# A change to a kernel

A Trainium2 kernel in raw Bass for eight cores. Each change is traced through the code before it is run; then its result is given, and at the end why.

## The inputs

From the reference program:

~~~python
D_MODEL = 2048
BATCH = 16
SEQ = 2048
DEPTH = 1
HEAD_DIM = 128
ATTN_PATTERNS = ((128, 1), (512, 4), (2048, 16))
N_GROUPS = len(ATTN_PATTERNS)
HEADS_PER_GROUP = 4
ATTN_QKV = N_GROUPS * HEADS_PER_GROUP * HEAD_DIM
ATTN_OUT = HEADS_PER_GROUP * HEAD_DIM
BLK = 128
CONV_WIDTH = 1024
CONV_K = 3
MEM_LEN = 256
MEM_HEADS = 4
MEM_HEAD_DIM = 256
MEM_W = MEM_HEADS * MEM_HEAD_DIM
N_BRANCH = 3
EPS = 1e-6
SPLIT_SIZES = (ATTN_QKV, ATTN_QKV, ATTN_QKV, ATTN_OUT,
               CONV_WIDTH, CONV_WIDTH, CONV_WIDTH, CONV_WIDTH,
               MEM_W, MEM_W, N_BRANCH * D_MODEL)
IN_COLS = int(sum(SPLIT_SIZES))
SPLIT_IDX = [int(i) for i in np.cumsum(SPLIT_SIZES)[:-1]]
kernel_name = "hybrid_dilated_attn_shortconv_memory_gated_merge"
def setup_inputs(seed: int = 0) -> dict:
    key = jax.random.key(seed)
    ks = jax.random.split(key, 16)
    f32 = jnp.float32
    def w(k, shape, fan_in):
        return jax.random.normal(k, shape, f32) * (fan_in ** -0.5)
    def gain(k, shape):
        return 1.0 + 0.02 * jax.random.normal(k, shape, f32)
    return {
        "x": jax.random.normal(ks[0], (BATCH, SEQ, D_MODEL), f32),
        "mem": jax.random.normal(ks[1], (BATCH, MEM_LEN, D_MODEL), f32),
        "norm_g": gain(ks[2], (D_MODEL,)),
        "mem_norm_g": gain(ks[3], (D_MODEL,)),
        "w_in": w(ks[4], (D_MODEL, IN_COLS), D_MODEL),
        "attn_q_norm": gain(ks[5], (N_GROUPS, HEAD_DIM)),
        "attn_k_norm": gain(ks[6], (N_GROUPS, HEAD_DIM)),
        "conv_w": w(ks[7], (CONV_K, CONV_WIDTH), CONV_K),
        "mem_w_kv": w(ks[8], (D_MODEL, 2 * MEM_W), D_MODEL),
        "mem_q_norm": gain(ks[9], (MEM_HEAD_DIM,)),
        "mem_k_norm": gain(ks[10], (MEM_HEAD_DIM,)),
        "w_br_attn": w(ks[11], (ATTN_OUT, D_MODEL), ATTN_OUT),
        "w_br_conv": w(ks[12], (CONV_WIDTH, D_MODEL), CONV_WIDTH),
        "w_br_mem": w(ks[13], (MEM_W, D_MODEL), MEM_W),
        "w_out": w(ks[14], (D_MODEL, D_MODEL), D_MODEL),
    }
~~~

## The kernel

This version passes the check below. Parts that the changes do not touch are left out, as marked.

~~~python
import contextlib
import numpy as np
import ml_dtypes
import concourse.bass as bass
import concourse.mybir as mybir
from concourse.bass_utils import run_bass_kernel_spmd
F32 = mybir.dt.float32
BF16 = mybir.dt.bfloat16
AF = mybir.ActivationFunctionType
ALU = mybir.AluOpType
S = 2048
D = 2048
# ... lines 13 to 15 left out
NW = 6
DEPTH = NW - 1
C_Q, C_K, C_V, C_ZA = 0, 1536, 3072, 4608
C_CB, C_CC, C_CV, C_CZ = 5120, 6144, 7168, 8192
C_MQ, C_MZ, C_G = 9216, 10240, 11264
# ... lines 21 to 35 left out
class Prog:
    ENGS = ("pe", "act", "dve", "pool", "sp")
    def __init__(self, dry):
        self.dry = dry
        self.ops = []
    def op(self, eng, fn, reads=(), writes=()):
        if self.dry:
            return
        o = _Op()
        o.eng, o.fn, o.reads, o.writes, o.is_dma = eng, fn, _parts(reads), _parts(writes), False
        o.token = None
        o.pre = None
        self.ops.append(o)
    def dma(self, eng, fn, chan, reads=(), writes=()):
        if self.dry:
            return
        o = _Op()
        o.eng, o.fn, o.reads, o.writes, o.is_dma = eng, fn, _parts(reads), _parts(writes), True
        n = chan.n
        chan.n += 1
        R = len(chan.sems)
        o.token = (chan.sems[n % R], 16 * (n // R + 1))
        o.pre = (chan.sems[n % R], 16 * (n // R)) if n >= R else None
        self.ops.append(o)
    def analyze(self, eng_sems, epoch=4096):
# ... lines 61 to 100 left out
        for o in self.ops:
            if o.need_sig and not o.is_dma:
                n = cnt[o.eng]
                cnt[o.eng] += 1
                sems = eng_sems[o.eng]
# ... lines 106 to 108 left out
    def emit(self, eng_name, eng):
        waited = {}
        for o in self.ops:
# ... lines 112 to 116 left out
            for sem, val in toks:
                k = id(sem)
                if waited.get(k, 0) < val:
                    eng.wait_ge(sem, val)
# ... lines 121 to 126 left out
def build(nseq=2, debug=False):
# ... lines 128 to 132 left out
    norm_g = din("norm_g", [D])
    mem_norm_g = din("mem_norm_g", [D])
    w_in = din("w_in", [D, INC])
    attn_q_norm = din("attn_q_norm", [3, 128])
    attn_k_norm = din("attn_k_norm", [3, 128])
    conv_w = din("conv_w", [3, 1024])
# ... lines 139 to 145 left out
    c_ident = din("c_ident", [128, 128], BF16)
# ... lines 147 to 154 left out
    ws = {
# ... lines 156 to 162 left out
    mts = nc.dram_tensor("mts", [4, 128, 16, 512], BF16, kind="Internal").ap()
# ... lines 164 to 170 left out
    }
    wnk = {"in": 16, "kv": 16, "ba": 4, "bc": 8, "bm": 8, "out": 16}
    es = contextlib.ExitStack()
    with es:
        def sb(name, shape, dt):
            return es.enter_context(nc.sbuf_tensor(name, list(shape), dt))
        hT = sb("hT", [128, 16, 2048], BF16)
        bo = sb("bo", [128, 20, 2048], BF16)
# ... lines 179 to 184 stand in the diff
        m2 = sb("m2", [128, 4, 512], BF16)
        gq = sb("gq", [128, 3], F32)
        gk = sb("gk", [128, 3], F32)
        gmq = sb("gmq", [128, 2], F32)
        gmk = sb("gmk", [128, 2], F32)
        cw = sb("cw", [128, 3, 8], F32)
        sml = sb("sml", [128, 16], F32)
        psb = [es.enter_context(nc.psum_tensor("ps%d" % i, [128, 512], F32)) for i in range(8)]
# ... lines 193 to 195 left out
        eng_sems["sp"] = []
        ch_w = _Chan([sem("c_w%d" % i) for i in range(NW)])
        ch_cv = _Chan([sem("c_cv%d" % i) for i in range(8)])
        ch_x = _Chan([sem("c_x%d" % i) for i in range(4)])
        ch_st = _Chan([sem("c_st%d" % i) for i in range(4)])
        ch_n = _Chan([sem("c_n%d" % i) for i in range(4)])
        ch_m = _Chan([sem("c_m%d" % i) for i in range(4)])
        ch_c = _Chan([sem("c_c%d" % i) for i in range(4)])
        def emit_all(P, plan):
            ps_idle = list(range(8))
            def ps_alloc():
                assert ps_idle, "all psum banks live"
                return ps_idle.pop(0)
            def ps_free(i):
                assert i not in ps_idle
                ps_idle.append(i)
            def PSB(i):
                return ("ps", i)
            def T(i):
                return tmp[:, i, :]
            def TB(i):
                return tmp[:, i, :].bitcast(BF16)
            def TK(i):
                return ("tmp", i)
            def BO(j, c=None):
                return ("bo", j) if c is None else ("bo", j, c)
            def mm(out, lhsT, rhs, start, stop, reads, writes):
                P.op("pe", lambda e: e.matmul(out, lhsT, rhs, start=start, stop=stop, skip_group_check=True),
                     reads, writes)
            def act(out, in_, func, reads, writes, scale=None, bias=None, accum_out=None):
                kw = {}
                if scale is not None:
                    kw["scale"] = scale
                if bias is not None:
                    kw["bias"] = bias
                if accum_out is not None:
                    kw["accum_out"] = accum_out
                P.op("act", lambda e: e.activation(out=out, in_=in_, func=func, **kw), reads, writes)
            def tt(eng, out, in0, in1, op, reads, writes):
                P.op(eng, lambda e: e.tensor_tensor(out=out, in0=in0, in1=in1, op=op), reads, writes)
            def stt(out, in0, scalar, in1, op0, op1, reads, writes):
                P.op("dve", lambda e: e.scalar_tensor_tensor(out=out, in0=in0, scalar=scalar, in1=in1,
                                                             op0=op0, op1=op1), reads, writes)
            def ts(eng, out, in0, scalar1, op0, reads, writes):
                P.op(eng, lambda e: e.tensor_scalar(out=out, in0=in0, scalar1=scalar1, scalar2=None, op0=op0),
                     reads, writes)
            def cp(eng, out, in_, reads, writes):
                if eng == "act":
                    P.op("act", lambda e: e.activation(out=out, in_=in_, func=AF.Copy), reads, writes)
                else:
                    P.op(eng, lambda e: e.tensor_copy(out=out, in_=in_), reads, writes)
            wst = {"req": [], "issued": 0, "consumed": 0, "conv": 0}
# ... lines 248 to 255 stand in the diff
                slot = n % NW
                off = 0
                for (name, j) in desc:
                    nk = wnk[name]
                    dst = wp[:, slot, off * 128:(off + nk) * 128].rearrange("p (k c) -> p k c", c=128)
                    src = ws[name][j]
                    P.dma("sp", lambda e, dst=dst, src=src: e.dma_start(out=dst, in_=src), ch_w,
                          reads=[("ws", name, j)], writes=[("w", slot)])
                    off += nk
            def w_prefetch(limit):
                w_convert_upto(limit + CONV_AHEAD - NW)
                while wst["issued"] < min(len(plan), limit):
                    w_issue(wst["issued"])
                    wst["issued"] += 1
            def wget_group(descs, hold=0):
                descs = [tuple(d) for d in descs]
                if P.dry:
                    wst["req"].extend(descs)
                    return [(None, None)] * len(descs)
                n0 = wst["consumed"]
                assert len(descs) <= NW
                for i, d in enumerate(descs):
                    assert plan[n0 + i] == d, (n0 + i, plan[n0 + i], d)
                w_convert_upto(n0 + CONV_AHEAD)
                while wst["issued"] < min(len(plan), n0 + NW - hold):
                    w_issue(wst["issued"])
                    wst["issued"] += 1
                wst["consumed"] += len(descs)
                out = []
                for i in range(len(descs)):
                    slot = (n0 + i) % NW
                    out.append((wp[:, slot, :].rearrange("p (k c) -> p k c", c=128), ("w", slot)))
                return out
# ... lines 289 to 320 stand in the diff
                chan = ch_n if eng == "pool" else ch_x
                def load(i):
                    src = tiles[i][0]
                    P.dma(eng, lambda e, s3=i % nx, src=src: e.dma_start(out=xs[s3], in_=src), chan, writes=xk[i % nx])
                def gain(i):
                    gvec = tiles[i][1]
                    if i == 0 or tiles[i - 1][1] is not gvec:
                        P.dma(eng, lambda e: e.dma_start(out=gb, in_=gvec.partition_broadcast(128)), chan, writes=gbk)
# ... lines 329 to 340 left out
                def turned(i):
                    s = i % 2
                    dstT, col, dst_keys = tiles[i][2:5]
                    for half in range(2):
                        b_ = ps_alloc()
                        pv = psb[b_][:].bitcast(BF16)
                        for q in range(8):
                            kc = half * 8 + q
                            o_ = pv[:, q * 128:(q + 1) * 128]
                            i_ = hb[s][:, kc * 128:(kc + 1) * 128]
                            P.op("pe", lambda e, o_=o_, i_=i_: e.transpose(o_, i_, ident[:]),
                                 hbk[s] + ["ident"], [PSB(b_)])
                        dst = dstT[:, half * 8:(half + 1) * 8, col:col + 128]
                        srcp = pv.rearrange("p (q t) -> p q t", t=128)
                        cp("act" if half == 0 else "dve", dst, srcp, [], [PSB(b_)] + dst_keys[half])
                        ps_free(b_)
                gain(0)
                for i in range(min(nx, nt)):
                    load(i)
                yield
# ... lines 361 to 366 stand in the diff
                        stats(i)
                        scaled(i)
# ... lines 369 to 379 stand in the diff
                for i, b_ in enumerate(banks):
                    act(sqv[:, i * 512:(i + 1) * 512], psb[b_][:], AF.Square, [], [PSB(b_), TK(t_sq)])
            def rms_b1(banks, t_sq):
                sqv = TB(t_sq)
                n = len(banks)
                sb_ = ps_alloc()
                for i in range(n):
                    mm(psb[sb_][:], ones[:], sqv[:, i * 512:(i + 1) * 512], i == 0, i == n - 1,
                       ["ones", TK(t_sq)], [PSB(sb_)])
                return sb_
            def rms_b2(banks, sb_, gains, outs, out_keys, ndim, t_r):
                act(T(t_r), psb[sb_][:], AF.Ln, [], [PSB(sb_), TK(t_r)], scale=1.0 / ndim, bias=EPS)
                ps_free(sb_)
# ... lines 393 to 404 left out
            def qk_chunk(wv, wk, c, gain, out, out_key):
                b_ = proj_fm(wv, wk, c)
                flush_pending()
                k = rr["n"] % 2
                rr["n"] += 1
                t_sq, t_r = (0, 1) if k == 0 else (5, 4)
                rms_a([b_], t_sq)
                def fin():
                    sb_ = rms_b1([b_], t_sq)
                    rms_b2([b_], sb_, [gain], [out], [out_key], 128, t_r)
                pend.append(fin)
            gains_keys = ["gq", "gk", "gmq", "gmk"]
            def silu_exp(zb, t):
                act(T(t), psb[zb][:], AF.Exp, [], [PSB(zb), TK(t)], scale=-1.0)
                act(T(t), T(t), AF.Ln, [], [TK(t)], bias=1.0)
                act(T(t), T(t), AF.Exp, [], [TK(t)], scale=-1.0)
# ... lines 421 to 440 stand in the diff
                        b_ = ps_alloc()
                        if not P.dry:
                            for kc in range(NKC):
                                mm(psb[b_][:, 0:256], wv[:, kc, :], mhT[:, kc, :], kc == 0, kc == NKC - 1,
                                   [wk] + MH, [PSB(b_)])
                        banks.append(b_)
                    if not P.dry:
# ... lines 448 to 451 left out
                        sb_ = ps_alloc()
                        for e in range(2):
                            mm(psb[sb_][:, 0:256], ones[:], sqv[:, e * 256:(e + 1) * 256], e == 0, e == 1,
                               ["ones", TK(0)], [PSB(sb_)])
                        act(T(1)[:, 0:256], psb[sb_][:, 0:256], AF.Ln, [], [PSB(sb_), TK(1)], scale=1.0 / 256, bias=EPS)
                        ps_free(sb_)
                        act(T(1)[:, 0:256], T(1)[:, 0:256], AF.Exp, [], [TK(1)], scale=-0.5)
                        for e in range(2):
                            stt(mkT[:, mh * 2 + e, :], psb[banks[e]][:, 0:256], gmk[:, e:e + 1], T(1)[:, 0:256],
# ... lines 461 to 467 stand in the diff
                        if P.dry:
                            continue
                        for mt in range(2):
                            for kc in range(NKC):
                                mm(psb[vb[mt]][:, q * 128:(q + 1) * 128], mhT[:, kc, mt * 128:(mt + 1) * 128],
                                   wv[:, kc, :], q == 0 and kc == 0, q == 3 and kc == NKC - 1,
                                   [wk] + MH, [PSB(vb[mt])])
                    for mt in range(2):
                        if not P.dry:
# ... lines 477 to 495 stand in the diff
                        d = DIL[g]
                        nbg_ = 16 // d
                        for jg in range(4):
                            b_ = ps_alloc()
                            for jj in range(4):
                                j = jg * 4 + jj
                                r, blk = j // nbg_, j % nbg_
                                st = blk * 128 * d + r
# ... lines 504 to 523 stand in the diff
                        jobs = []
                        for p_ in range(2):
                            tiles = []
                            for qi in range(2):
                                b = 4 * c + 2 * p_ + qi
                                oc = slice((b - 4 * c) * 128, (b - 4 * c + 1) * 128)
                                qa = qT[0][:, b * 128:(b + 1) * 128]
                                if b >= 1:
                                    tiles.append((2 * qi, kT[0][:, (b - 1) * 128:b * 128], qa, Vt[0][:, b - 1, :], oc, 0))
                                tiles.append((2 * qi + 1, kT[0][:, b * 128:(b + 1) * 128], qa, Vt[0][:, b, :], oc, 0))
                            jobs.append((tiles, m01[:], "m01", 128))
                        for p_ in range(2):
                            tiles = []
                            for qi in range(2):
                                r = 2 * p_ + qi
                                oc = slice(r, 512, 4)
                                qa = qT[1][:, c * 512 + r:(c + 1) * 512:4]
                                if c >= 1:
                                    kb = c - 1
                                    tiles.append((2 * qi, kT[1][:, kb * 512 + r:(kb + 1) * 512:4], qa,
                                                  Vt[1][:, r * 4 + kb, :], oc, 1))
                                tiles.append((2 * qi + 1, kT[1][:, c * 512 + r:(c + 1) * 512:4], qa,
                                              Vt[1][:, r * 4 + c, :], oc, 1))
                            jobs.append((tiles, m01[:], "m01", 128))
                        tiles = []
                        for r in range(16):
                            tiles.append((r, kT[2][:, r:2048:16], qT[2][:, c * 512 + r:(c + 1) * 512:16],
                                          Vt[2][:, r, :], slice(r, 512, 16), 2))
                        jobs.append((tiles, m2[:, c, :], "m2", 32))
# ... lines 553 to 574 stand in the diff
                        pv_ = TB(pslot)
                        for (slot, ka, qa, va, oc, g_) in tiles:
# ... lines 577 to 631 stand in the diff
                MP = [[("mT", 12), ("mT", 13)], [("mT", 14), ("mT", 15)]]
                def mem_q(u):
                    qb = []
                    for e in range(2):
                        qb.append(proj_fm(u["wq"][e][0], u["wq"][e][1], u["c"]))
                        act(sqt[:, e * 512:(e + 1) * 512], psb[qb[e]][:], AF.Square, [], [PSB(qb[e])] + MSQ)
                    u["qb"] = qb
                def mem_rms(u):
                    sb_ = ps_alloc()
                    for e in range(2):
                        mm(psb[sb_][:], ones[:], sqt[:, e * 512:(e + 1) * 512], e == 0, e == 1, ["ones"] + MSQ,
                           [PSB(sb_)])
                    rms_b2(u["qb"], sb_, [gmq[:, 0:1], gmq[:, 1:2]], [mqt[:, 0:512], mqt[:, 512:1024]],
                           [MMQ, MMQ], 256, 0)
                def mem_scores(u):
                    mh = u["mh"]
# ... lines 648 to 657 left out
                def mem_values(u):
                    mh = u["mh"]
# ... lines 660 to 672 left out
                def mem_gate(u):
                    mh, c = u["mh"], u["c"]
                    cs = slice(c * 512, (c + 1) * 512)
# ... lines 676 to 693 left out
                for mh in range(4):
                    wqs = wget_group([[("in", (C_MQ + mh * 256 + e * 128) // 128)] for e in range(2)],
                                     hold=2 if mh else 0)
# ... lines 697 to 699 left out
                    for c in range(4):
                        u = {"n": nun, "mh": mh, "c": c, "wq": wqs, "wz": wzs}
# ... lines 702 to 705 left out
                        mem_rms(u)
                        if prev is not None:
                            mem_gate(prev)
                        mem_scores(u)
                        prev = u
                if not P.dry:
                    mem_values(prev)
# ... lines 713 to 719 stand in the diff
                mT = Db[:].rearrange("p a b -> p (a b)").rearrange("p (k t) -> p k t", t=512)
                late = []
                def mt_store(dc, c):
                    r = (dc * 4 + c) % 16
                    P.dma("sp", lambda e, r=r, c=c, dc=dc: e.dma_start(out=mts[c][:, dc, :], in_=mT[:, r, :]),
                          ch_m, reads=[("mT", r)], writes=[("mts", c)])
                def mt_load(c):
                    P.dma("sp", lambda e, c=c: e.dma_start(out=bo[:, 0:16, c * 512:(c + 1) * 512], in_=mts[c]),
                          ch_m, reads=[("mts", c)], writes=[BO(j, c) for j in range(16)])
                for dc in range(16):
                    n0 = wst["consumed"]
                    wts = wget_group([[("in", (C_G + br * 2048 + dc * 128) // 128)] for br in range(3)]
# ... lines 732 to 735 left out
                    for c in range(4):
                        cs = slice(c * 512, (c + 1) * 512)
# ... lines 738 to 771 left out
                def xload(n):
                    nbk, t = groups[n]
                    P.dma("sp", lambda e, xs_=4 + n % 3, rows=slice(t * 128, (t + 1) * 128),
                          cols=slice(nbk * 512, (nbk + 1) * 512), si=si: e.dma_start(out=T(xs_), in_=x[si, rows, cols]),
                          ch_x, writes=[TK(4 + n % 3)])
# ... lines 777 to 816 left out
        plan = emit_all(Prog(dry=True), None)
        P = Prog(dry=False)
# ... lines 819 to 872 left out
~~~

## The check

Each version is built for the chip and then run in the instruction-level simulator with its race detector on. The run must end, and the outputs must be finite and agree with the reference within bounds. A version can fail by a data race, a semaphore race, a deadlock, NaN or inf, wrong values, a read of memory that it has not written, or a refusal by the build. The simulator fills memory that was never written with NaN and refuses most reads of bytes that still belong to an earlier tile. The race detector takes semaphore waits and drains, with what follows from them, as order. Queue order serves between TensorE's matmuls and transposes, except in the row-tile case below; on another engine it does not order a compute instruction's write after an earlier compute instruction's read, whatever the distance. It also counts as data races, when nothing orders them, two engines on one PSUM bank and 32-partition quadrant, reads included; two matmuls from different row tiles of one tiling mode into one bank and quadrant; and two Pool instructions in which different Q7 cores both read or both write the same 16 partitions, the cores being counted from each operand's start partition. A wait on an engine's compute instruction covers its earlier compute instructions. Most reads of SBUF or PSUM bytes last written under another tensor's name are refused, padding included.

## Change 1, to the kernel above

~~~diff
--- before.py
+++ after.py
@@ -179,6 +179,7 @@
         Db = sb("Db", [128, 4, 2048], BF16)
         wp = sb("wp", [128, NW, 2048], BF16)
         tmp = sb("tmp", [128, 7, 512], F32)
+        ub = sb("ub", [128, 2, 514], F32)
         ident = sb("ident", [128, 128], BF16)
         ones = sb("ones", [128, 128], BF16)
         m01 = sb("m01", [128, 512], BF16)
@@ -248,8 +249,10 @@
             CONV_AHEAD = 32
             def w_convert_upto(n):
                 while wst["conv"] < min(len(plan), n):
-                    for (name, j) in plan[wst["conv"]]:
-                        convert(name, j)
+                    k = wst["conv"]
+                    gate = [("hT", 1, min(3, (k - NW) // 2 + 1))] if k >= NW else []
+                    for (name, j) in plan[k]:
+                        convert(name, j, gate)
                     wst["conv"] += 1
             def w_issue(n):
                 desc = plan[n]
@@ -289,32 +292,35 @@
             def wget(*desc):
                 return wget_group([desc])[0]
             conv_done = set()
-            def convert(name, j):
+            def convert(name, j, gate):
                 if (name, j) in conv_done:
                     return
                 conv_done.add((name, j))
                 dst = ws[name][j]
                 src = wsrc[name][j]
-                P.dma("pool", lambda e: e.dma_start(out=dst, in_=src), ch_cv, writes=[("ws", name, j)])
-            if not P.dry:
+                P.dma("pool", lambda e: e.dma_start(out=dst, in_=src), ch_cv, reads=gate, writes=[("ws", name, j)])
+            def cdma(dst, src, key):
+                P.dma("sp", lambda e: e.dma_start(out=dst, in_=src, allow_slow_non_contiguous=True), ch_c, writes=[key])
+            def constants():
                 with nc.allow_non_contiguous_dma(reason="tiny const loads"):
-                    def cdma(dst, src, key):
-                        P.dma("sp", lambda e: e.dma_start(out=dst, in_=src, allow_slow_non_contiguous=True), ch_c, writes=[key])
-                    cdma(ident[:], c_ident, "ident")
+                    cdma(gq[:], attn_q_norm.rearrange("g e -> e g"), "gq")
+                    cdma(gk[:], attn_k_norm.rearrange("g e -> e g"), "gk")
                     cdma(m01[:], c_m01, "m01")
                     cdma(m2[:].rearrange("p a b -> p (a b)"), c_m2, "m2")
-                    cdma(gq[:], attn_q_norm.rearrange("g e -> e g"), "gq")
-                    cdma(gk[:], attn_k_norm.rearrange("g e -> e g"), "gk")
+                    cdma(cw[:], conv_w.rearrange("j (c p) -> p j c", p=128), "cw")
                     cdma(gmq[:], mem_q_norm.rearrange("(e p) -> p e", p=128), "gmq")
                     cdma(gmk[:], mem_k_norm.rearrange("(e p) -> p e", p=128), "gmk")
-                    cdma(cw[:], conv_w.rearrange("j (c p) -> p j c", p=128), "cw")
+            if not P.dry:
+                cdma(ident[:], c_ident, "ident")
                 P.op("dve", lambda e: e.memset(ones[:], 1.0), writes=["ones"])
-            def norm_transpose(tiles, xslots, eng):
+            def norm_transpose(tiles, xslots, eng, first):
                 nx = len(xslots)
                 xs = [bo[:, k:k + 2, :].rearrange("p a b -> p (a b)").bitcast(F32) for k in xslots]
                 xk = [[BO(k), BO(k + 1)] for k in xslots]
-                gb = tmp[:, 0:4, :].rearrange("p a b -> p (a b)")
-                gbk = [TK(k) for k in range(4)]
+                if first:
+                    gb, gbk = bo[:, 8:10, :].rearrange("p a b -> p (a b)").bitcast(F32), [BO(8), BO(9)]
+                else:
+                    gb, gbk = tmp[:, 0:4, :].rearrange("p a b -> p (a b)"), [TK(k) for k in range(4)]
                 hb = [Db[:, 0, :], Db[:, 1, :]]
                 hbk = [[("mT", k) for k in range(4)], [("mT", k) for k in range(4, 8)]]
                 nt = len(tiles)
@@ -361,6 +367,8 @@
                 for i in range(nt + 1):
                     if i >= 1:
                         turned(i - 1)
+                    if first:
+                        yield
                     if i < nt:
                         if i:
                             gain(i)
@@ -369,11 +377,13 @@
                         if i + nx < nt:
                             load(i + nx)
                     yield
+            def HT(*cs):
+                return [("hT", half, c) for half in range(2) for c in cs]
             def proj_fm(wv, wk, c):
                 b_ = ps_alloc()
                 for kc in range(NKC):
                     mm(psb[b_][:], wv[:, kc, :], hT[:, kc, c * 512:(c + 1) * 512], kc == 0, kc == NKC - 1,
-                       [wk, "hT.0", "hT.1"], [PSB(b_)])
+                       [wk] + HT(c), [PSB(b_)])
                 return b_
             def rms_a(banks, t_sq):
                 sqv = TB(t_sq)
@@ -421,20 +431,22 @@
             ykeys = []
             MK = [("mT", k) for k in range(4)]
             MV = [("mT", k) for k in range(4, 8)]
-            mhT = Db[:, 2:4, :].rearrange("p a b -> p (a b)").rearrange("p (k t) -> p k t", t=256)
-            MH = [("mT", k) for k in range(8, 16)]
+            def memrows(si):
+                if si == 0:
+                    return bo[:, 10:12, :].rearrange("p a b -> p (a b)").rearrange("p (k t) -> p k t", t=256), [BO(10), BO(11)]
+                return (Db[:, 2:4, :].rearrange("p a b -> p (a b)").rearrange("p (k t) -> p k t", t=256),
+                        [("mT", k) for k in range(8, 16)])
             def norms(si, xslots, eng):
-                tiles = [(x[si, i * 128:(i + 1) * 128, :], norm_g, hT, i * 128, [["hT.0"], ["hT.1"]])
+                mhT, MH = memrows(si)
+                tiles = [(x[si, i * 128:(i + 1) * 128, :], norm_g, hT, i * 128, [[("hT", 0, i // 4)], [("hT", 1, i // 4)]])
                          for i in range(16)]
                 tiles += [(mem[si, i * 128:(i + 1) * 128, :], mem_norm_g, mhT, i * 128, [MH, MH]) for i in range(2)]
-                return norm_transpose(tiles, xslots, eng)
+                return norm_transpose(tiles, xslots, eng, si == 0)
             for si in range(nseq):
-                if si == 0 and not P.dry:
-                    for _ in norms(0, (16, 18, 14, 12), "sp"):
-                        pass
                 mkT = Db[:, 0, :].rearrange("p (k t) -> p k t", t=256)
                 mv = Db[:, 1, :].rearrange("p (m c) -> p m c", c=1024)
-                for mh in range(4):
+                mhT, MH = memrows(si)
+                def mem_keys(mh):
                     banks = []
                     for e in range(2):
                         wv, wk = wget(("kv", mh * 2 + e))
@@ -461,7 +473,7 @@
                                 ALU.mult, ALU.mult, [TK(1), "gmk"], [PSB(banks[e])] + MK)
                     for b_ in banks:
                         ps_free(b_)
-                for nbg in range(2):
+                def mem_vals(nbg):
                     vb = [ps_alloc(), ps_alloc()]
                     for q in range(4):
                         wv, wk = wget(("kv", 8 + nbg * 4 + q))
@@ -477,19 +489,92 @@
                             cp("act" if mt == 0 else "dve", mv[:, mt, nbg * 512:(nbg + 1) * 512], psb[vb[mt]][:],
                                [], [PSB(vb[mt])] + MV)
                         ps_free(vb[mt])
+                if si:
+                    for mh in range(4):
+                        mem_keys(mh)
+                    mem_vals(0)
+                    mem_vals(1)
+                def convw(j):
+                    return wget_group([[("in", (cb_ + j * 128) // 128)] for cb_ in (C_CZ, C_CB, C_CC, C_CV)])
+                def conv_block(j, wts):
+                    (wZ, kZ), (wB, kB), (wC, kC), (wV, kV) = wts
+                    for c in range(4):
+                        u, uk = ub[:, c % 2, :], ("ub", c % 2)
+                        un, unk = ub[:, 1 - c % 2, :], ("ub", 1 - c % 2)
+                        if c == 0:
+                            P.op("pool", lambda e, u=u: e.memset(u[:, 0:2], 0.0), [], [uk])
+                        bZ = proj_fm(wZ, kZ, c)
+                        silu_exp(bZ, 3)
+                        tt("dve", T(3), psb[bZ][:], T(3), ALU.mult, [], [PSB(bZ), TK(3)])
+                        ps_free(bZ)
+                        yield
+                        bB = proj_fm(wB, kB, c)
+                        tt("dve", T(3), psb[bB][:], T(3), ALU.mult, [], [PSB(bB), TK(3)])
+                        ps_free(bB)
+                        yield
+                        bC = proj_fm(wC, kC, c)
+                        cp("act", u[:, 2:514], psb[bC][:], [], [PSB(bC), uk])
+                        ps_free(bC)
+                        yield
+                        bV = proj_fm(wV, kV, c)
+                        tt("dve", u[:, 2:514], psb[bV][:], u[:, 2:514], ALU.mult, [], [PSB(bV), uk])
+                        ps_free(bV)
+                        if c < 3:
+                            cp("pool", un[:, 0:2], u[:, 512:514], [uk], [unk])
+                        ts("pool", T(2), u[:, 2:514], cw[:, 0, j:j + 1], ALU.mult, [uk, "cw"], [TK(2)])
+                        stt(T(2), u[:, 1:513], cw[:, 1, j:j + 1], T(2), ALU.mult, ALU.add, [uk, "cw"], [TK(2)])
+                        stt(T(2), u[:, 0:512], cw[:, 2, j:j + 1], T(2), ALU.mult, ALU.add, [uk, "cw"], [TK(2)])
+                        tt("pool", bo[:, 4 + j, c * 512:(c + 1) * 512], T(2), T(3), ALU.mult, [TK(2), TK(3)],
+                           [BO(4 + j)])
+                        yield
+                MEMSTEPS = (((mem_keys, 0), (mem_keys, 1)), ((mem_keys, 2), (mem_keys, 3), (mem_vals, 0)),
+                            ((mem_vals, 1),))
                 for h in range(4):
-                    qT = [bo[:, 4 + g, :] for g in range(3)]
-                    kT = [bo[:, 7 + g, :] for g in range(3)]
-                    Vt = [bo[:, 10 + g, :].rearrange("p (j e) -> p j e", e=128) for g in range(3)]
-                    szc = bo[:, 13, :]
+                    if si == 0 and h:
+                        for f_, k_ in MEMSTEPS[h - 1]:
+                            f_(k_)
+                    qT = [bo[:, 12 + g, :] for g in range(3)]
+                    kT = [bo[:, 15 + g, :] for g in range(3)]
+                    Vt = [v_.rearrange("p (j e) -> p j e", e=128) for v_ in (bo[:, 18, :], bo[:, 19, :], Db[:, 2, :])]
+                    VK = [[BO(18)], [BO(19)], [("mT", k_) for k_ in range(8, 12)]]
+                    szc = Db[:, 3, :]
+                    ZK = [("mT", k_) for k_ in range(12, 16)]
+                    if si == 0 and h == 0:
+                        wqk = wget_group([[("in", (cb_ + g * 512) // 128)] for g in range(3) for cb_ in (C_Q, C_K)],
+                                         hold=NW)
+                        if not P.dry:
+                            nrm = norms(0, (0, 2, 4, 6), "sp")
+                            next(nrm)
+                            constants()
+                            for i in range(4):
+                                next(nrm)
+                                next(nrm)
+                                w_prefetch(i + 1)
+                            next(nrm)
+                            for c in range(4):
+                                for i, (wv, wk) in enumerate(wqk):
+                                    g, which = i // 2, i % 2
+                                    qk_chunk(wv, wk, c, (gq, gk)[which][:, g:g + 1],
+                                             (qT, kT)[which][g][:, c * 512:(c + 1) * 512],
+                                             [BO((12, 15)[which] + g)])
+                                    if c == 0:
+                                        w_prefetch(min(NW, i + 5))
+                                    if c == 3:
+                                        w_prefetch(NW + i + 1)
+                                    if 0 < i < 5:
+                                        next(nrm, None)
+                                    if i < 4:
+                                        next(nrm, None)
                     for g in range(3):
                         for which, cbase, dst, gn, gkey in ((0, C_Q, qT[g], gq, "gq"), (1, C_K, kT[g], gk, "gk")):
+                            if si == 0 and h == 0:
+                                continue
                             wv, wk = wget(("in", (cbase + g * 512 + h * 128) // 128))
                             if P.dry:
                                 continue
                             for c in range(4):
                                 qk_chunk(wv, wk, c, gn[:, g:g + 1], dst[:, c * 512:(c + 1) * 512],
-                                         [BO((4 if which == 0 else 7) + g)])
+                                         [BO((12 if which == 0 else 15) + g)])
                         wv, wk = wget(("in", (C_V + g * 512 + h * 128) // 128))
                         if P.dry:
                             continue
@@ -504,20 +589,22 @@
                                 for kc in range(NKC):
                                     mm(psb[b_][:, jj * 128:(jj + 1) * 128], hT[:, kc, st:st + 127 * d + 1:d],
                                        wv[:, kc, :], jj == 0 and kc == 0, jj == 3 and kc == NKC - 1,
-                                       [wk, "hT.0", "hT.1"], [PSB(b_)])
+                                       [wk] + HT(*((jg,) if d == 1 else (jj,) if d == 4 else range(4))), [PSB(b_)])
                             flush_pending()
                             cp("act" if jg % 2 == 0 else "dve", Vt[g][:, jg * 4:(jg + 1) * 4, :],
-                               psb[b_][:].rearrange("p (j e) -> p j e", e=128), [], [PSB(b_), BO(10 + g)])
+                               psb[b_][:].rearrange("p (j e) -> p j e", e=128), [], [PSB(b_)] + VK[g])
                             ps_free(b_)
                     wv, wk = wget(("in", (C_ZA + h * 128) // 128))
                     if P.dry:
+                        convw(2 * h)
+                        convw(2 * h + 1)
                         continue
                     for c in range(4):
                         b_ = proj_fm(wv, wk, c)
                         flush_pending()
                         silu_exp(b_, 2 + c % 2)
                         tt("dve", szc[:, c * 512:(c + 1) * 512], psb[b_][:], T(2 + c % 2), ALU.mult, [TK(2 + c % 2)],
-                           [PSB(b_), BO(13)])
+                           [PSB(b_)] + ZK)
                         ps_free(b_)
                     alljobs = []
                     for c in range(4):
@@ -553,22 +640,22 @@
                         for ji, jb in enumerate(jobs):
                             alljobs.append((c, ji, len(jobs), jb))
                     cstate = {}
-                    PSLOTS = (2, 3, 0)
+                    PSLOTS = (0, 5, 1)
                     def job_front(idx):
                         c, ji, nj, (tiles, mask, mkey, w_) = alljobs[idx]
-                        if ji == 0:
-                            cstate[c] = {"numb": ps_alloc(), "denb": ps_alloc(), "done": 0,
-                                         "nmm": sum(len(j[3][0]) for j in alljobs if j[0] == c)}
                         sb_ = ps_alloc()
                         pslot = PSLOTS[idx % 3]
                         for ti, (slot, ka, qa, va, oc, g_) in enumerate(tiles):
                             mm(psb[sb_][:, slot * w_:(slot + 1) * w_], ka, qa, ti == 0, ti == len(tiles) - 1,
-                               [BO(4 + g_), BO(7 + g_)], [PSB(sb_)])
+                               [BO(12 + g_), BO(15 + g_)], [PSB(sb_)])
                         act(TB(pslot)[:, 0:512], psb[sb_][:], AF.Exp, [], [PSB(sb_), TK(pslot)], scale=128 ** -0.5)
                         ps_free(sb_)
                         tt("dve", TB(pslot)[:, 0:512], TB(pslot)[:, 0:512], mask, ALU.mult, [mkey], [TK(pslot)])
                     def job_back(idx):
                         c, ji, nj, (tiles, mask, mkey, w_) = alljobs[idx]
+                        if ji == 0:
+                            cstate[c] = {"numb": ps_alloc(), "denb": ps_alloc(), "done": 0,
+                                         "nmm": sum(len(j[3][0]) for j in alljobs if j[0] == c)}
                         st_ = cstate[c]
                         numb, denb = st_["numb"], st_["denb"]
                         pslot = PSLOTS[idx % 3]
@@ -577,55 +664,32 @@
                             first = st_["done"] == 0
                             last = st_["done"] == st_["nmm"] - 1
                             rhs = pv_[:, slot * w_:(slot + 1) * w_]
-                            mm(psb[numb][:, oc], va, rhs, first, last, [TK(pslot), BO(10 + g_)], [PSB(numb)])
+                            mm(psb[numb][:, oc], va, rhs, first, last, [TK(pslot)] + VK[g_], [PSB(numb)])
                             mm(psb[denb][:, oc], ones[:], rhs, first, last, [TK(pslot), "ones"], [PSB(denb)])
                             st_["done"] += 1
                         if ji == nj - 1:
                             act(T(4), psb[denb][:], AF.Ln, [], [PSB(denb), TK(4)])
                             ps_free(denb)
                             act(T(4), T(4), AF.Exp, [], [TK(4)], scale=-1.0)
-                            tt("dve", T(4), T(4), szc[:, c * 512:(c + 1) * 512], ALU.mult, [BO(13)], [TK(4)])
+                            tt("dve", T(4), T(4), szc[:, c * 512:(c + 1) * 512], ALU.mult, ZK, [TK(4)])
                             tt("dve", bo[:, h, c * 512:(c + 1) * 512], psb[numb][:], T(4), ALU.mult, [TK(4)],
                                [PSB(numb), BO(h)])
                             ps_free(numb)
                     flush_pending()
                     NJ = len(alljobs)
-                    for idx in range(NJ + 2):
-                        if idx < NJ:
-                            job_front(idx)
-                        if idx >= 2:
-                            job_back(idx - 2)
-                uf = bo[:, 12:15, :].rearrange("p a b -> p (a b)").bitcast(F32)
-                ukeys = [BO(12), BO(13), BO(14)]
-                if not P.dry:
-                    P.op("pool", lambda e: e.memset(uf[:, 0:2], 0.0), [], ukeys)
-                for j in range(8):
-                    (wB, kB), (wC, kC), (wV, kV), (wZ, kZ) = wget_group(
-                        [[("in", (cb_ + j * 128) // 128)] for cb_ in (C_CB, C_CC, C_CV, C_CZ)])
-                    if P.dry:
-                        continue
-                    for c in range(4):
-                        bC = proj_fm(wC, kC, c)
-                        bV = proj_fm(wV, kV, c)
-                        bB = proj_fm(wB, kB, c)
-                        bZ = proj_fm(wZ, kZ, c)
-                        cs = slice(c * 512, (c + 1) * 512)
-                        cp("act", T(0), psb[bC][:], [], [PSB(bC), TK(0)])
-                        ps_free(bC)
-                        tt("dve", uf[:, 2 + c * 512:2 + (c + 1) * 512], psb[bV][:], T(0), ALU.mult, [TK(0)],
-                           [PSB(bV)] + ukeys)
-                        ps_free(bV)
-                        ts("pool", T(1), uf[:, 2 + c * 512:2 + (c + 1) * 512], cw[:, 0, j:j + 1], ALU.mult,
-                           ukeys + ["cw"], [TK(1)])
-                        stt(T(1), uf[:, 1 + c * 512:1 + (c + 1) * 512], cw[:, 1, j:j + 1], T(1), ALU.mult, ALU.add,
-                            ukeys + ["cw"], [TK(1)])
-                        stt(T(1), uf[:, c * 512:(c + 1) * 512], cw[:, 2, j:j + 1], T(1), ALU.mult, ALU.add,
-                            ukeys + ["cw"], [TK(1)])
-                        act(T(2), psb[bZ][:], AF.Silu, [], [PSB(bZ), TK(2)])
-                        ps_free(bZ)
-                        tt("dve", T(2), psb[bB][:], T(2), ALU.mult, [], [PSB(bB), TK(2)])
-                        ps_free(bB)
-                        tt("pool", bo[:, 4 + j, cs], T(1), T(2), ALU.mult, [TK(1), TK(2)], [BO(4 + j)])
+                    def attention():
+                        for idx in range(NJ + 2):
+                            if idx < NJ:
+                                job_front(idx)
+                            if idx >= 2:
+                                job_back(idx - 2)
+                            yield
+                    steps = attention()
+                    for j in (2 * h, 2 * h + 1):
+                        for _ in conv_block(j, convw(j)):
+                            next(steps, None)
+                    for _ in steps:
+                        pass
                 sqt, mqt = Db[:, 2, 0:1024], Db[:, 2, 1024:2048]
                 pts = [Db[:, 3, 0:1024], Db[:, 3, 1024:2048]]
                 MSQ, MMQ = [("mT", 8), ("mT", 9)], [("mT", 10), ("mT", 11)]
@@ -713,7 +777,7 @@
                     mem_gate(prev)
                 if debug and si == 0 and not P.dry:
                     P.dma("sp", lambda e: e.dma_start(out=dbg[:, 0:16 * 2048], in_=hT[:].rearrange("p a b -> p (a b)")),
-                          ch_st, reads=["hT.0", "hT.1"], writes=["dbg0"])
+                          ch_st, reads=HT(0, 1, 2, 3), writes=["dbg0"])
                     P.dma("sp", lambda e: e.dma_start(out=dbg[:, 16 * 2048:36 * 2048],
                                                       in_=bo[:].rearrange("p a b -> p (a b)")),
                           ch_st, reads=[BO(j) for j in range(20)], writes=["dbg1"])
~~~

### Trace

**Step 1, the hunks in order.**
- `ub`: new SBUF tensor [128, 2, 514] F32.
- `w_convert_upto`/`convert`: pool DMAs get a read key `("hT", 1, …)` from k = 6 on.
- `constants()`: constant loads on `ch_c` move later; `ident` and `ones` stay first.
- `norm_transpose`: for `first`, the gain row is in bo 8,9; one more yield per tile.
- `HT`/`proj_fm`: hT keys become (half, chunk).
- `memrows`: mhT is bo 10,11 for si = 0 and Db 2,3 otherwise.
- `mem_keys`/`mem_vals`: functions, run before h = 1..3 for si = 0.
- `convw`/`conv_block`: a generator on `ub`, T(2), T(3), writing bo 4+j.
- Head loop: q in bo 12-14, k in bo 15-17, V in bo 18, 19 and Db 2, szc in Db 3; first Q/K projections interleaved with the norms.
- Attention: tmp slots 0, 5, 1; numb/denb allocated in `job_back`; interleaved with the conv.
- Debug read keys.

**Step 2, does SBUF still fit?** Bytes per partition: hT 65536, bo 81920, Db 16384, wp 24576, tmp 14336, ub 4112, ident 256, ones 256, m01 1024, m2 4096, gq 12, gk 12, gmq 8, gmk 8, cw 96, sml 64. The sum is 212696. The Trainium skill gives about 208 KiB usable, so little remains. Rounding each tensor to 32 bytes gives 212800; to 64 bytes it gives 212992. Any constants that the builder places itself are not visible. It fits on the printed figures, with little to spare.

**Step 3, does the dry plan match the real order?** Dry, si = 0, h = 0: six Q/K descriptors, then V for g = 0,1,2, then ZA, then `convw(0)`, `convw(1)`. Real: the same six, V ×3, ZA, then `conv_block(j, convw(j))` for j = 0, 1. `MEMSTEPS` runs in both modes, and `if si:` too. The four convs are ordered Z,B,C,V in the list and in the unpacking. The plan assertion holds.

**Step 4, weight slots.** `hold=NW` makes the limit 0, so nothing is issued at first. The four `w_prefetch(i + 1)` calls issue n = 0..3. In c = 0, i = 0 issues n = 4, i = 1 issues n = 5, both before their first reader. In c = 3, `w_prefetch(NW + i + 1)` issues n = 6+i into slot i, after the last matmul on weight i. The V request at n0 = 6 has limit 12, already reached; the next, n0 = 7, issues n = 12 into slot 0, whose V matmuls are recorded. `convw` at n0 issues up to n0+5, whose slot last held n0-1, finished. No weight is overwritten early in program order.

**Step 5, is hT written before each read?** Call 2k+2 of the generator runs `turned(k-1)`. Before c = 0 there are 1+8+1 = 10 calls, reaching `turned(3)`: columns 0-511 exist. Each c makes 8 calls: 18 gives `turned(7)`, 26 gives `turned(11)`, 34 gives `turned(15)`, 42 exceeds the 39 yields. All norms, the two memory tiles included, end before V. `next(nrm, None)` absorbs the excess.

**Step 6, are the finer hT keys complete?** V with d = 1: st = (4jg+jj)·128, chunk jg. With d = 4: r = jg, blk = jj, st = 512jj + jg, last column 512jj + jg + 508, chunk jj. With d = 16 all four chunks are named. `turned` writes `("hT", half, i // 4)`. `_parts` is left out; three-part keys such as `("ws", name, j)` already pass through it.

**Step 7, can the gate deadlock?** The initial `wget_group` converts 32 plan entries before any norm is recorded, so those gates find no writer and wait for nothing. They only make later hT writes wait on the conversions. Later gates name hT writes already recorded. Every dependency points backwards in one list and each engine emits in list order, so no cycle forms. The gate DMA does not touch hT, so a lost gate wait would race nothing.

**Step 8, row overlaps at si = 0.** x slots bo 0-7, gain 8-9, mhT 10-11, q/k 12-17, V 18-19 and Db 2, szc Db 3, hb Db 0-1: disjoint. Conv at h = 0 writes bo 4,5 after the norms. bo 10,11 are written by j = 6,7 at h = 3, after `(mem_vals, 1)` at the head of h = 3, with `MH` naming the same BO keys. mkT/mv reuse hb under mT 0-7. For si = 1 mhT in Db 2,3 is consumed before h = 0 writes V there, keys mT 8-15 on both sides. Each reuse is visible to the analyzer.

**Step 9, conv halo.** c = 0: `memset(u[:, 0:2])`, data in 2..513, then `cp("pool", un[:, 0:2], u[:, 512:514], [uk], [unk])` carries the last two values. At c = 1 ACT fills 2:514 of the other half, so columns 0,1 are written. Taps 1:513 and 0:512 are shifts one and two, as before. c = 3 copies none; j+1, c = 0 clears ub 0. The ACT write of c+1 names the key that Pool wrote, DVE's product names it again, and the stt reads it: the halo order follows. All Pool operands are SBUF from partition 0, so the cores agree. z·exp(-ln(1+exp(-z))) equals silu.

**Step 10, tmp and PSUM in the interleave.** Attention uses T 0, 5, 1, 4; conv uses T 2, 3, with T(3) living across yields untouched. Front idx reuses slot idx%3 after back(idx-3). A conv bank is freed before each yield; numb, denb and one score bank make three live. 20 jobs take 22 steps, the conv yields 32 times, so attention finishes. `first` clears only its own numb or denb bank; `job_front` no longer needs `cstate`.

**Step 11, are unwritten score columns dangerous?** At c = 0 the tiles for b = 0 and group 1 skip slots, yet `Exp` reads 512 columns. Does the bank hold anything infinite or unwritten? `ps_idle` is a FIFO of eight; V, ZA and rms sums have cycled every bank with full fp32 writes since the transposes. Values near 128 scale to about 11, finite, and no matmul reads those slots.

**Step 12, hidden parts.** `stats`, `scaled`, `analyze` and the call of `norms(1, …)` are left out; the latter's signature is unchanged. Same-engine ordering there cannot be checked.

**Step 13, forecast.** No fault was found. The riskiest new access is the stt read of the `ub` halo written by Pool, closed by `[uk], [unk]`; next is the first Q/K pass on hT, closed by the ten generator calls. The remaining risk is the small SBUF margin and the unprinted analyzer. A pass is expected.

Verdict before the run: it passes the check (chance of passing: 77 in 100).

### Result

The version passed the check. It also gave the right result on a Trainium2 chip.

## Why change 1 passed

A near version failed with a data race:

~~~text
RaceCondition: Single-core race (core 0)
WRITE(bo) without proper synchronization with prior op WRITE(bo) that updates c_x3 to 32, but this WRITE only waited on c_x3 >= 16. The prior op is SDMA packets on HWDGE queue of SP (qSPDynamicHW) engines 0,1,2,3,4,5,6,7,8,9,10,11,12,13,14,15 (#17 on engine 0).
Prior Instruction I-51424 :  SP DMACopy out=[dt.float32@bo_set+4096:[[20480, 128], [1, 2048]]] in=[dt.float32@x_set+1572864:[[2048, 128], [1, 2048]]] queue=qSPDynamicHW mode=Copy oob_is_err=True cce_op=AluOpType.bypass single_packet=False ant_dge_precooked=True  update:S[c_x3]+=16
[cut]
~~~

From that version to this one (the hunks that bear on the fault; 10 others are left out):

~~~diff
--- before.py
+++ after.py
@@ -500,8 +534,10 @@
                         for f_, k_ in MEMSTEPS[h - 1]:
                             f_(k_)
-                    qT = [bo[:, 4 + g, :] for g in range(3)]
-                    kT = [bo[:, 7 + g, :] for g in range(3)]
-                    Vt = [bo[:, 10 + g, :].rearrange("p (j e) -> p j e", e=128) for g in range(3)]
-                    szc = bo[:, 13, :]
+                    qT = [bo[:, 12 + g, :] for g in range(3)]
+                    kT = [bo[:, 15 + g, :] for g in range(3)]
+                    Vt = [v_.rearrange("p (j e) -> p j e", e=128) for v_ in (bo[:, 18, :], bo[:, 19, :], Db[:, 2, :])]
+                    VK = [[BO(18)], [BO(19)], [("mT", k_) for k_ in range(8, 12)]]
+                    szc = Db[:, 3, :]
+                    ZK = [("mT", k_) for k_ in range(12, 16)]
                     if si == 0 and h == 0:
                         wqk = wget_group([[("in", (cb_ + g * 512) // 128)] for g in range(3) for cb_ in (C_Q, C_K)],
~~~

The place most easily broken is the first Q/K pass, which runs while x loads into `bo` are still in flight.

`next(nrm)` reaches ten calls before c = 0, so `turned(3)` and `load(7)` are already recorded. Staging uses `bo` rows 0 to 7, and the gain row uses 8 and 9. The pass writes `(qT, kT)[which][g]` under `[BO((12, 15)[which] + g)]`.

Here `qT = [bo[:, 12 + g, :] ...]` and `kT = [bo[:, 15 + g, :] ...]` make rows and keys agree, clear of staging and of `memrows(0)` in rows 10 and 11.

The near version had `bo[:, 4 + g, :]` and `bo[:, 7 + g, :]` under those same keys 12 to 17, so the analyzer could not see the overlap. The message fits exactly. Offset 4096 in float32 is row 4, and 1572864 / 2048 = 768 is the start of tile 6. Counting `gain(0)` as n = 0, load 6 is n = 7, which is `c_x3` at 32. The unordered write is cut from the message. It is likely the first q output, group 0, which had waited only for load 2 (n = 3, value 16).

The rule comes from the message: a write over bytes that an earlier SP DMA wrote must be ordered after that DMA, by a wait on its full count or by what follows from other waits. The Trainium skill likewise says that only the full increment shows the data landed.

The trace in hindsight. The forecast was right. Step 8 decided it: x slots in rows 0-7, gain 8-9, mhT 10-11, q/k 12-17, all disjoint. It did not quote the match between the key `BO((12, 15)[which] + g)` and the view, which is what the near version lacked. Step 13 ranked the `ub` halo and the hT reads as riskiest instead.

The byte sum, the 10 generator calls before c = 0, the 39 yields, the 22 attention steps and the 32 conv yields all recount.

The result settles the doubts about the small SBUF margin and the left-out analyzer for this version. Step 11's "Values near 128" was a guess, and steps 6 and 12 rested on left-out lines.

To carry over. When dependency keys are written by hand apart from the views, and work is interleaved with loads in flight, check that each written row equals its key and lies outside the staging rows.
